# A change to a kernel

A Trainium2 kernel in raw Bass. Each change is traced through the code before it is run; then its result is given, and at the end why.

## The inputs

From the reference program:

~~~python
D_MODEL = 1024
BATCH = 1
SEQ = 256
DEPTH = 2
PLE_DIM = 256
NORM_EPS = 1e-6
MASK_VALUE = -1e30
SWA_Q_HEADS = 8
SWA_KV_HEADS = 2
SWA_HEAD_DIM = 64
SWA_WINDOW = 128
ROT_DIM = SWA_HEAD_DIM // 4
ROPE_THETA = 500000.0
GLA_HEADS = 4
GLA_DK = 64
GLA_DV = 128
GLA_GATE_RANK = 16
GLA_GATE_NORM = 16.0
GLA_CHUNK = 64
GDN_HEADS = 4
GDN_DK = 128
GDN_DV = 128
GDN_CONV = 4
GDN_CHUNK = 64
N_BRANCH = 3
N_GROUPS = 4
EXPERTS_PER_GROUP = 8
N_EXPERTS = N_GROUPS * EXPERTS_PER_GROUP
EXPERT_FF = 512
TOP_K = 2
MOE_BLOCK = 128
SWA_Q = SWA_Q_HEADS * SWA_HEAD_DIM
SWA_KV = SWA_KV_HEADS * SWA_HEAD_DIM
GLA_K = GLA_HEADS * GLA_DK
GLA_V = GLA_HEADS * GLA_DV
GDN_K = GDN_HEADS * GDN_DK
GDN_V = GDN_HEADS * GDN_DV
GDN_QKV = 2 * GDN_K + GDN_V
IN_SPLITS = (SWA_Q, SWA_KV, SWA_KV,
             GLA_K, GLA_K, GLA_V, GLA_GATE_RANK, GLA_V,
             GDN_QKV, GDN_HEADS, GDN_HEADS, GDN_V,
             N_BRANCH * D_MODEL)
IN_DIM = sum(IN_SPLITS)
~~~

The reference program's inputs, by name, type and shape:

~~~text
x: float32 [1, 256, 1024]
p: float32 [2, 1, 256, 256]
positions: int32 [1, 256]
attn_norm: float32 [2, 1024]
w_in: float32 [2, 1024, 7448]
q_norm: float32 [2, 64]
k_norm: float32 [2, 64]
sinks: float32 [2, 8]
gla_wa2: float32 [2, 16, 256]
gla_ba: float32 [2, 256]
gla_norm: float32 [2, 128]
gdn_conv: float32 [2, 4, 1536]
gdn_a_log: float32 [2, 4]
gdn_dt_bias: float32 [2, 4]
gdn_norm: float32 [2, 128]
w_br_a: float32 [2, 512, 1024]
w_br_b: float32 [2, 512, 1024]
w_br_c: float32 [2, 512, 1024]
w_o: float32 [2, 1024, 1024]
ffn_norm: float32 [2, 1024]
w_coarse: float32 [2, 1024, 4]
b_coarse: float32 [2, 4]
w_fine: float32 [2, 1024, 32]
b_fine: float32 [2, 32]
w_gate_e: float32 [2, 32, 1024, 512]
w_up_e: float32 [2, 32, 1024, 512]
w_down_e: float32 [2, 32, 512, 1024]
ple_norm: float32 [2, 1024]
w_ple_gate: float32 [2, 1024, 1024]
w_ple: float32 [2, 256, 1024]
~~~

## The kernel

This version passes the check below. Parts that the changes do not touch are left out, as marked.

~~~python
from contextlib import ExitStack
import numpy as np
import concourse.bass as bass
from concourse import mybir
F32 = mybir.dt.float32
I32 = mybir.dt.int32
ALU = mybir.AluOpType
ACT = mybir.ActivationFunctionType
AX = mybir.AxisListType
P = 128
D = 1024
SEQ = 256
T = SEQ // P
# ... lines 14 to 20 left out
H = 4
# ... lines 22 to 60 left out
BASE = 8
# ... lines 62 to 64 left out
def _tables():
# ... lines 66 to 72 left out
    t["base"] = _s // BASE == _c // BASE
    t["base_at"] = _s % BASE == np.arange(BASE)[None, :]
# ... lines 75 to 121 left out
def _build(nc, a, ctx):
# ... lines 123 to 140 left out
    work = sb("work", [P, 3 * SLOT + 16384])
# ... lines 142 to 157 left out
    A = Arena(work[:, 3 * SLOT:])
    scratch = Arena(work[:, 0:3 * SLOT])
    def table(name):
        o, n = TABLE_AT[name]
        return tab[:, o:o + n]
# ... lines 163 to 168 left out
    ident = table("ident")
    causal, after = table("causal"), table("after")
    ct = A.take(T, 1536)
# ... lines 172 to 191 left out
    spread = base_flat[:, 0:512].rearrange("p (m r c) -> p m r c", m=T * H, r=BASE)
    base_c, Xc, base_t = [base_flat[:, 512 + 64 * i:576 + 64 * i].rearrange("p (m c) -> p m c", m=T * H)
# ... lines 194 to 588 left out
    def _(pool):
# ... lines 590 to 592 left out
        for L in range(L_N):
# ... lines 594 to 596 left out
            for l, b in enumerate(LEVELS):
                for t in range(T):
# ... lines 599 to 602 left out
                    pool.tensor_tensor(lower[:, t], AT[:, t],
                                       table(f"level{b}").unsqueeze(1).broadcast_to([P, 4, P]),
# ... lines 605 to 610 left out
    def _(pe):
# ... lines 612 to 616 left out
        for L in range(L_N):
# ... lines 618 to 687 left out
            for t in range(T):
                last = mm(ps[:, 6, SEQ + 8 * t:SEQ + 8 * (t + 1)], beta_parts[:, t * P:(t + 1) * P], table("stack8"),
# ... lines 690 to 699 left out
            for t in range(T):
                for i, m in enumerate((causal, after, table("chunk0"), table("chunk1"))):
# ... lines 702 to 704 left out
            pe.wait_ge(s_ct.sem, s_ct.at(L, 3))
            gB = tmpA.rearrange("p t (h s) -> p t h s", h=H)
            for t in range(T):
                for hh in range(H):
                    last = mm(ps[:, 2 + t, hh * P:(hh + 1) * P], gB[:, t, hh, :], causal, start=True, stop=True)
                last.then_inc(s_Gr_p.sem, 1)
            def c_transposes(i, src, b, ready):
                ready()
                for t in range(T):
                    for hh in range(H):
                        last = tr(ps[:, b + t, hh * P:(hh + 1) * P], src[:, t, hh * P:(hh + 1) * P], ident)
                last.then_inc(s_trc_p.sem, 1)
            def k_ready():
                pe.wait_ge(s_kqn.sem, L + 1)
                pe.wait_ge(s_pj_act.sem, s_pj_act.at(L, 1))
                pe.wait_ge(s_G.sem, s_G.at(L, 2))
            c_transposes(0, ct[:, :, 512:1024], 6, k_ready)
            def kb_ready():
                pe.wait_ge(s_kb.sem, L + 1)
                pe.wait_ge(s_pj_dve.sem, s_pj_dve.at(L, 2))
            c_transposes(1, tmpk, 4, kb_ready)
            need(J_AKV)
            pe.wait_ge(s_pj_act.sem, s_pj_act.at(L, 1))
            token_major(J_AKV, 0, 0, 0, 512)
            def q_ready():
                pe.wait_ge(s_trc.sem, s_trc.at(L, 1))
            c_transposes(2, ct[:, :, 0:512], 6, q_ready)
            token_major(J_AKV, 1, 1, 0, 512).then_inc(s_static_used.sem, 1)
            for t in range(T):
                pe.wait_ge(s_trc.sem, s_trc.at(L, 2))
                pe.wait_ge(s_dm.sem, s_dm.at(L, t + 1))
                for hh in range(H):
                    last = mm(ps[:, 2 + t, hh * P:(hh + 1) * P], kT_c[:, hh, t * P:(t + 1) * P],
                              kbT_c[:, hh, t * P:(t + 1) * P], start=True, stop=True)
                last.then_inc(s_A_p.sem, 1)
            for t in range(T):
                pe.wait_ge(s_trc.sem, s_trc.at(L, 3))
                for hh in range(H):
                    last = mm(ps[:, 4 + t, hh * P:(hh + 1) * P], kT_c[:, hh, t * P:(t + 1) * P],
                              qT_c[:, hh, t * P:(t + 1) * P], start=True, stop=True)
                last.then_inc(s_at_p.sem, 1)
            def qd_ready():
                pe.wait_ge(s_qd.sem, L + 1)
            def repeat_base():
                pe.wait_ge(s_rows.sem, L + 1)
                mm(ps[:, 2, :], table("base"), base_flat[:, 0:512], start=True, stop=True).then_inc(s_base_p.sem, 1)
            units = [(J_BK, 0), (J_BK, 1), (J_AQ, 0), (J_AQ, 1)]
            def unit(i, halfway=lambda: None):
                j, t = units[i]
                if t == 0:
                    need(j)
                    pe.wait_ge(s_pj_act.sem, s_pj_act.at(L, 2 + i // 2))
                last = token_major(j, t, t, 0, 512, halfway=halfway)
                if t == 1:
                    last.then_inc(s_static_used.sem, 1)
            def turn(i):
                for t in range(T):
                    pe.wait_ge(s_XT.sem, s_XT.at(L, 2 * i + t + 1))
                    if i == 0:
                        pe.wait_ge(s_trc.sem, s_trc.at(L, 4))
                    for hh in range(H):
                        last = tr(ps[:, 6 + t, hh * P:(hh + 1) * P], XT[:, t, hh, :], ident)
                    last.then_inc(s_Xt_p.sem, 1)
            def level(l):
                for t in range(T):
                    pe.wait_ge(s_lv.sem, s_lv.at(L, 2 * l + t + 1))
                    pe.wait_ge(s_X.sem, s_X.at(L, 2 * l + t + 1))
                    for hh in range(H):
                        last = mm(ps[:, 2 + t, hh * P:(hh + 1) * P], lower[:, t, hh, :], X[:, t, hh, :],
                                  start=True, stop=True)
                    last.then_inc(s_P_p.sem, 1)
                for t in range(T):
                    pe.wait_ge(s_P.sem, s_P.at(L, 2 * l + t + 1))
                    if l == 0:
                        pe.wait_ge(s_at.sem, s_at.at(L, t + 1))
                    for hh in range(H):
                        last = mm(ps[:, 4 + t, hh * P:(hh + 1) * P], Pm[:, t, hh, :],
                                  XT[:, t, hh, :], start=True, stop=True)
                    if l == 1:
                        for hh in range(H):
# ... lines 785 to 794 stand in the diff
            unit(3)
            level(1)
            pe.wait_ge(s_pj_act.sem, s_pj_act.at(L, 4))
            for t in range(T):
                mm(ps[:, 0, t * 256:(t + 1) * 256], lr_parts[:, t * P:(t + 1) * P], wa2[:, :],
                   start=True, stop=False)
                last = mm(ps[:, 0, t * 256:(t + 1) * 256], table("ones")[0:1, :], ba_b[:, :],
                          start=False, stop=True)
            last.then_inc(s_z.sem, 1)
            level(2)
            for t in range(T):
                pe.wait_ge(s_X.sem, s_X.at(L, 2 * len(LEVELS) + t + 1))
                for hh in range(H):
                    mm(ps[:, 2 + t, hh * P:(hh + 1) * P], kg[:, t, hh * P:(hh + 1) * P], XT[:, t, hh, :],
                       start=True, stop=True)
                for hh in range(H):
                    last = mm(ps[:, 4 + t, hh * P:(hh + 1) * P], XT[:, t, hh, :],
                              ct[:, t, 1024 + hh * P:1024 + (hh + 1) * P], start=True, stop=True)
                last.then_inc(s_wu_p.sem, 1)
            def scan(n, meanwhile=lambda: None):
                t, r = n // 2, CHUNK * (n % 2)
                if n:
                    pe.wait_ge(s_S.sem, s_S.at(L, n))
                    m = CHUNK if r == 0 else P
                    for hh in range(H):
                        last = mm(ps[0:m, 6, hh * P:(hh + 1) * P], wT[:, hh, t * P:t * P + m], Sc[:, hh, :],
                                  start=True, stop=True)
                    last.then_inc(s_ws.sem, 1)
                if n:
                    for hh in range(H):
                        mm(ps[r:r + CHUNK, 2 + t, hh * P:(hh + 1) * P], qdT_c[:, hh, t * P + r:t * P + r + CHUNK],
                           Sc[:, hh, :], start=(hh == 0), stop=(hh == H - 1), skip_group_check=True)
                meanwhile()
                pe.wait_ge(s_vn.sem, s_vn.at(L, n + 1))
                if n < 3:
                    for hh in range(H):
                        last = mm(ps[:, 7, hh * P:(hh + 1) * P], kd[r:r + CHUNK, t, hh * P:(hh + 1) * P],
                                  vnew[r:r + CHUNK, t, hh * P:(hh + 1) * P], start=True, stop=True)
                    last.then_inc(s_ds.sem, 1)
                if r:
                    for half in range(2):
                        o = CHUNK * half
                        for hh in range(H):
                            last = mm(ps[o:o + CHUNK, 2 + t, hh * P:(hh + 1) * P], attG[:, t, hh, o:o + CHUNK],
                                      vnew[:, t, hh * P:(hh + 1) * P],
                                      start=(t == 0 and half == 0 and hh == 0), stop=(hh == H - 1), skip_group_check=True)
                    last.then_inc(s_oc.sem, 1)
            def gla_state_product(n):
                t, r = n // 2, CHUNK * (n % 2)
                b = 1 - n % 2
                if n == 2:
                    pe.wait_ge(s_Sb.sem, s_Sb.at(L, 1))
                for g in range(2):
                    last = mm(ps[:, b, g * 256:(g + 1) * 256], kdb[r:r + CHUNK, t, g * P:(g + 1) * P],
                              bt[r:r + CHUNK, t, 512 + g * 256:512 + (g + 1) * 256], start=True, stop=True)
                last.then_inc(s_du_p.sem, 1)
            scan(0)
            pe.wait_ge(s_wu.sem, s_wu.at(L, 2))
            pe.wait_ge(s_lar.sem, L + 1)
            for t in range(T):
                mm(ps[:, 0, t * 256:(t + 1) * 256], causal, la[:, t, :], start=True, stop=True)
            for t in range(T):
                mm(ps[:, 1, t * 256:(t + 1) * 256], after, la[:, t, :], start=True, stop=True)
            for t in range(T):
                for g in range(2):
                    for n in range(2):
                        o = 4 * g + 2 * t + n
                        last = mm(ps[:, 4, o:o + 1], la[:, t, g * P:(g + 1) * P],
                                  table("chunk0" if n == 0 else "chunk1")[:, 0:1], start=True, stop=True)
            last.then_inc(s_b_p.sem, 1)
            scan(1)
            pe.wait_ge(s_qke.sem, L + 1)
            for i, src in enumerate((qe, ke)):
                for g in range(2):
                    for t in range(T):
                        last = tr(ps[:, 4 + i, (2 * g + t) * P:(2 * g + t + 1) * P], src[:, t, g * P:(g + 1) * P], ident)
            last.then_inc(s_trb_p.sem, 1)
            gla_state_product(0)
            scan(2)
            gla_state_product(1)
# ... lines 875 to 1040 left out
            mm(ps[:, 5, 0:E], table("before"), chosen[:, 0, :], start=True, stop=True)
            mm(ps[:, 5, E:2 * E], table("before"), chosen[:, 1, :], start=True, stop=False)
            mm(ps[:, 5, E:2 * E], table("ones"), chosen[:, 0, :], start=False, stop=True)
            mm(ps[:, 5, 2 * E:3 * E], table("ones"), chosen[:, 0, :], start=True, stop=False)
            mm(ps[:, 5, 2 * E:3 * E], table("ones"), chosen[:, 1, :], start=False, stop=True).then_inc(s_pos_p.sem, 1)
# ... lines 1046 to 1210 left out
    def _(act):
        def fn(*args, **kw):
            return nc.scalar.activation(*args, **kw)
        eps, one = table("eps"), table("one")
# ... lines 1215 to 1223 left out
        for L in range(L_N):
            def rms_of_x(n, tiles=range(T)):
                for t in tiles:
# ... lines 1227 to 1237 left out
                    else:
                        fn(rms[:, t:t + 1], ss[:, t:t + 1], ACT.Sqrt, scale=4.0 / D, bias=table("eps4")
# ... lines 1240 to 1245 left out
            for g in range(3):
# ... lines 1247 to 1254 left out
                fn(ct[:, :, g * 512:(g + 1) * 512], ps[:, 2:4, :], ACT.Copy, scale=0.5
# ... lines 1256 to 1329 left out
            def o_norm(n):
# ... lines 1331 to 1336 left out
                fn(rmso[:, n], sso[:, n], ACT.Sqrt, scale=4.0 / P, bias=table("eps4")).then_inc(s_onr.sem, 1)
# ... lines 1338 to 1442 left out
    def _(dve):
        v = nc.vector
        tt, ts, stt = v.tensor_tensor, v.tensor_scalar, v.scalar_tensor_tensor
        def over(ap, shape):
            return ap.broadcast_to(shape)
# ... lines 1448 to 1485 left out
        for L in range(L_N):
# ... lines 1487 to 1514 left out
                dve.wait_ge(s_static_used.sem, chunk_used(L, J_CQ + g))
                if g:
                    dve.wait_ge(s_ct_p.sem, s_ct_p.at(L, g))
                src = ps[:, b:b + 2, :].rearrange("p a (m n) -> p (a m) n", m=2)
                for d in range(4):
                    for m in range(4):
                        w = taps[:, 4 * g + m, 3 - d:4 - d]
                        if d == 0:
                            last = ts(conv_y[:, m, :], src[:, m, :], w, None, ALU.mult)
                        else:
                            last = stt(out=conv_y[:, m, d:], in0=src[:, m, 0:SEQ - d], scalar=w,
                                       in1=conv_y[:, m, d:], op0=ALU.mult, op1=ALU.add)
                    if d < 3:
                        dve.drain()
                last.then_inc(s_conv_y.sem, 1)
                dve.wait_ge(s_conv_e.sem, s_conv_e.at(L, g + 1))
                twice_gated(conv_y, conv_e, conv_y).then_inc(s_conv_s.sem, 1)
            conv(0)
            conv(1)
            conv(2)
            dve.wait_ge(s_gexp.sem, s_gexp.at(L, 1))
            twice_gated(cg, cg, ps[:, 4:6, :]).then_inc(s_pj_dve.sem, 1)
            dve.wait_ge(s_beta_e.sem, s_beta_e.at(L, 2))
            tt(gdec, ba[:, :, 4:8], over(row("dt_bias").unsqueeze(1), [P, T, H]), ALU.add)
            ts(beta, beta, 1.0, 0.5, ALU.add, ALU.mult)
            dve.drain()
            stt(out=gabs, in0=gdec, scalar=-1.0, in1=gdec, op0=ALU.mult, op1=ALU.max).then_inc(s_g.sem, 1)
            dve.wait_ge(s_beta_e.sem, s_beta_e.at(L, 3))
            stt(out=gdec, in0=gdec, scalar=0.0, in1=gabs, op0=ALU.max, op1=ALU.add).then_inc(s_g.sem, 1)
            dve.wait_ge(s_g.sem, s_g.at(L, 2))
            stt(out=gdec, in0=gdec, scalar=-1.0, in1=over(nea.unsqueeze(1), [P, T, H]), op0=ALU.mult,
                op1=ALU.mult).then_inc(s_g.sem, 1)
            dve.wait_ge(s_g.sem, s_g.at(L, 3))
            v.tensor_copy(tmpA.rearrange("p t (h s) -> p t h s", h=H), over(gdec.unsqueeze(3), [P, T, H, P])
                          ).then_inc(s_g.sem, 1)
            def heads(ap):
                return ap.rearrange("p t (h n) -> p t h n", n=P)
            dve.wait_ge(s_ct.sem, s_ct.at(L, 3))
            for i in range(2):
                tt(kg, ct[:, :, i * 512:(i + 1) * 512], ct[:, :, i * 512:(i + 1) * 512], ALU.mult)
                dve.drain()
                last = v.tensor_reduce(ssq[:, :, 4 * i:4 * i + 4], heads(kg), AX.X, ALU.add)
                if i == 0:
                    dve.drain()
            last.then_inc(s_nsq.sem, 1)
            dve.wait_ge(s_nr.sem, L + 1)
            v.reciprocal(ssq, ssq)
            dve.drain()
            ts(ssq[:, :, 0:4], ssq[:, :, 0:4], float(128 ** -0.5), None, ALU.mult)
            dve.drain()
            qc, kc, vc = ct[:, :, 0:512], ct[:, :, 512:1024], ct[:, :, 1024:1536]
            def by_head(out, in0, scale, **kw):
                return tt(heads(out), heads(in0), over(scale.unsqueeze(3), [P, T, H, P]), ALU.mult)
            by_head(kc, kc, ssq[:, :, 4:8])
            by_head(qc, qc, ssq[:, :, 0:4]).then_inc(s_kqn.sem, 1)
            dve.drain()
            by_head(tmpk, kc, beta).then_inc(s_kb.sem, 1)
            by_head(vc, vc, beta)
            dve.wait_ge(s_gexp.sem, s_gexp.at(L, 2))
            twice_gated(br, br, ps[:, 4:6, :]).then_inc(s_pj_dve.sem, 1)
            dve.wait_ge(s_G.sem, s_G.at(L, 2))
            dve.wait_ge(s_att.sem, 16 * (L + 1))
            for t in range(T):
                dve.wait_ge(s_Gr_p.sem, s_Gr_p.at(L, t + 1))
                tt(decT[:, t], ps[:, 2 + t, :].rearrange("p (h n) -> p h n", h=H),
                   over(table("not_causal_big").unsqueeze(1), [P, 4, P]), ALU.subtract).then_inc(s_dm.sem, 1)
            tt(betaG, beta, expG[:, :, 0, :], ALU.mult)
            dve.drain()
            by_head(kg, kc, betaG)
            by_head(kd, kc, expG[:, :, 1, :])
            for t in range(T):
                dve.wait_ge(s_dec.sem, s_dec.at(L, t + 1))
                dve.wait_ge(s_A_p.sem, s_A_p.at(L, t + 1))
                tt(AT[:, t], ps[:, 2 + t, :].rearrange("p (h n) -> p h n", h=H), decT[:, t], ALU.mult
                   ).then_inc(s_A.sem, 1)
            dve.drain()
            base = over(table("base").unsqueeze(1), [P, 4, P])
            for t in range(T):
                tt(X[:, t], AT[:, t], base, ALU.mult)
            dve.drain()
            for t in range(T):
                v.tensor_reduce(base_c[:, 4 * t:4 * t + 4, :], X[:, t].rearrange("p h (b c) -> p h c b", c=BASE),
                                AX.X, ALU.add)
            dve.drain()
            every = [P, T * H, BASE, BASE]
            tt(spread, over(base_c.unsqueeze(2), every), over(table("base_at").unsqueeze(1).unsqueeze(3), every),
               ALU.mult).then_inc(s_rows.sem, 1)
            v.tensor_copy(Xc, over(table("base_at").unsqueeze(1), [P, T * H, BASE]))
            dve.wait_ge(s_trc_p.sem, s_trc_p.at(L, 3))
            by_head(qc, qc, expG[:, :, 0, :]).then_inc(s_qd.sem, 1)
            for t in range(T):
                dve.wait_ge(s_at_p.sem, s_at_p.at(L, t + 1))
                tt(attG[:, t], ps[:, 4 + t, :].rearrange("p (h n) -> p h n", h=H), decT[:, t], ALU.mult
                   ).then_inc(s_at.sem, 1)
            def heads_of(bank):
                return ps[:, bank, :].rearrange("p (h n) -> p h n", h=H)
            def gla_log_a():
                dve.wait_ge(s_z.sem, s_z.at(L, 1))
                v.tensor_copy(la.rearrange("p t n -> p (t n)"), ps[:, 0, :])
                dve.drain()
                stt(out=zab, in0=la, scalar=-1.0, in1=la, op0=ALU.mult, op1=ALU.max).then_inc(s_z.sem, 1)
            dve.wait_ge(s_base_p.sem, L + 1)
            spread_rows = ps[:, 2, :].rearrange("p (m r c) -> p m r c", m=T * H, r=BASE)
            for m in range(BASE - 1):
                rest = [P, T * H, BASE - 1 - m]
                tt(base_t[:, :, m + 1:], spread_rows[:, :, m, m + 1:], over(Xc[:, :, m:m + 1], rest), ALU.mult)
                dve.drain()
                tt(Xc[:, :, m + 1:], Xc[:, :, m + 1:], base_t[:, :, m + 1:], ALU.subtract)
                dve.drain()
            blocks = [P, 4, P // BASE, BASE]
            for t in range(T):
                tt(XT[:, t].rearrange("p h (b c) -> p h b c", c=BASE), over(Xc[:, 4 * t:4 * t + 4].unsqueeze(2), blocks),
                   over(table("base").rearrange("p (b c) -> p b c", c=BASE).unsqueeze(1), blocks), ALU.mult
                   ).then_inc(s_XT.sem, 1)
            def take_turned(i):
                for t in range(T):
                    dve.wait_ge(s_Xt_p.sem, s_Xt_p.at(L, 2 * i + t + 1))
                    v.tensor_copy(X[:, t], heads_of(6 + t)).then_inc(s_X.sem, 1)
                dve.drain()
            take_turned(0)
            for l in range(len(LEVELS)):
                if l == 2:
                    gla_log_a()
                for t in range(T):
                    dve.wait_ge(s_D_p.sem, s_D_p.at(L, 2 * l + t + 1))
                    if l == 1:
                        tt(X[:, t], X[:, t], heads_of(6 + t), ALU.subtract)
                    last = tt(XT[:, t], XT[:, t], heads_of(4 + t), ALU.subtract)
                    last.then_inc((s_XT if l == 0 else s_X).sem, 1)
                if l == 0:
                    take_turned(1)
                dve.drain()
            def scan_v(n):
                t, r = n // 2, CHUNK * (n % 2)
                rs = slice(r, r + CHUNK)
                if n == 0:
                    dve.wait_ge(s_wu_p.sem, s_wu_p.at(L, 1))
                    v.tensor_copy(vnew[rs, t, :], ps[rs, 4, :]).then_inc(s_vn.sem, 1)
                else:
                    dve.wait_ge(s_ws.sem, s_ws.at(L, n))
                    tt(vnew[rs, t, :], u[rs, t, :], ps[rs, 6, :], ALU.subtract).then_inc(s_vn.sem, 1)
            def scan_S(n):
                t = n // 2
                dve.wait_ge(s_ds.sem, s_ds.at(L, n + 1))
                new = ps[:, 7, :].rearrange("p (h n) -> p h n", h=H)
                if n == 0:
                    v.tensor_copy(Sc, new).then_inc(s_S.sem, 1)
                else:
                    tt(Sc, Sc, over(expG[:, t, 2 + n % 2, :].unsqueeze(2), [P, H, P]), ALU.mult)
                    dve.drain()
                    tt(Sc, Sc, new, ALU.add).then_inc(s_S.sem, 1)
                dve.drain()
            diag = over(table("pair_diag").unsqueeze(1), [P, 2, 256])
            def gla_state(n):
                t = n // 2
                dve.wait_ge(s_du_p.sem, s_du_p.at(L, n + 1))
                new = ps[:, 1 - n % 2, :].rearrange("p (g n) -> p g n", g=2)
                if n == 0:
                    tt(Sb[:, 0], new, diag, ALU.mult).then_inc(s_Sb.sem, 1)
                else:
                    tt(dum, new, diag, ALU.mult)
                    dve.drain()
                    for g in range(2):
                        last = stt(out=Sb[:, n, g, :], in0=Sb[:, n - 1, g, :], scalar=decB[:, g, t, n % 2:n % 2 + 1],
                                   in1=dum[:, g, :], op0=ALU.mult, op1=ALU.add)
                    last.then_inc(s_Sb.sem, 1)
                dve.drain()
            scan_v(0)
            dve.wait_ge(s_la.sem, s_la.at(L, 1))
            stt(out=la, in0=la, scalar=0.0, in1=zab, op0=ALU.min, op1=ALU.subtract).then_inc(s_la.sem, 1)
            dve.wait_ge(s_la.sem, s_la.at(L, 2))
# ... lines 1686 to 1755 left out
            for odd in range(2):
                last = stt(out=scores[:, odd:HEADS_A:2, 0:P], in0=ps[:, 4 + odd, :].rearrange("p (h n) -> p h n", n=P),
                           scalar=sc, in1=over(table("swa0").unsqueeze(1), [P, 4, P]), op0=ALU.mult, op1=ALU.add)
# ... lines 1759 to 1762 left out
            for odd, b in enumerate((6, 4)):
                last = stt(out=scores[:, odd:HEADS_A:2, P:3 * P],
                           in0=ps[:, b:b + 2, :].rearrange("p a (h n) -> p (a h) n", n=SEQ), scalar=sc,
                           in1=over(table("swa1").unsqueeze(1), [P, 4, SEQ]), op0=ALU.mult, op1=ALU.add)
# ... lines 1767 to 1817 left out
            for t in range(T):
                stt(out=oh_g[:, t, :], in0=gl[:, t, :], scalar=gmx[:, t:t + 1], in1=table("desc4"), op0=ALU.is_equal,
# ... lines 1820 to 1840 left out
            experts_iota = over(table("iota32").unsqueeze(1), [P, T, E])
# ... lines 1842 to 1851 left out
            def select(dst, at):
                for t in range(T):
                    last = tt(dst[:, t], over(uq[:, t, bass.ds(at, TILES)].unsqueeze(2), [P, TILES, CAP]),
                              over(table("place").unsqueeze(1), [P, TILES, CAP]), ALU.is_equal)
                return last
            select(sel, 0).then_inc(s_sel0.sem, 1)
            iota = table("iota32")
# ... lines 1859 to 2037 left out
~~~

## The check

Each version is built for the chip and then run in the instruction-level simulator with its race detector on. The run must end, and the outputs must be finite and agree with the reference within bounds. A version can fail by a data race, a semaphore race, a deadlock, NaN or inf, wrong values, a read of memory that it has not written, or a refusal by the build. The simulator fills memory that was never written with NaN and refuses most reads of bytes that still belong to an earlier tile.

## Change 1, to the kernel above

~~~diff
--- before.py
+++ after.py
@@ -785,10 +785,8 @@
                             last = mm(ps[:, 6 + t, hh * P:(hh + 1) * P], XT[:, t, hh, :],
                                       Pm[:, t, hh, :], start=True, stop=True)
                     last.then_inc(s_D_p.sem, 1)
-            def after_first_half():
-                c_transposes(3, ct[:, :, 0:512], 6, qd_ready)
-                repeat_base()
-            unit(0, after_first_half)
+            unit(0, repeat_base)
+            c_transposes(3, ct[:, :, 0:512], 6, qd_ready)
             unit(1, lambda: turn(0))
             level(0)
             unit(2, lambda: turn(1))
~~~

### Trace

1. The single hunk removes `after_first_half`, which ran `c_transposes(3, ct[:, :, 0:512], 6, qd_ready)` and then `repeat_base()` in the middle of `unit(0)`.
 - Now `repeat_base` alone is the halfway call of `unit(0)`, and the transposes follow the whole of `unit(0)`.
 - Touched: PSUM banks 0, 2, 6 and 7; `ct` columns 0:512; `base_flat`; semaphores s_rows, s_base_p, s_qd, s_trc_p, s_trc. No shape changes and no wait is deleted.

2. The new TensorE order is: at products (s_at_p 1, 2), first half of `unit(0)`, wait s_rows L+1, base matmul to bank 2, second half of `unit(0)`, wait s_qd L+1, 8 transposes to banks 6 and 7, s_trc_p 4, then `unit(1, turn(0))`.
 - The 8 transposes carry one increment, so s_trc_p still reaches 4 in this layer.

3. Can s_rows arrive? VectorE increments it on the `spread` multiply. Ahead of that stand waits on s_dec and s_A_p, the latter incremented by TensorE before the at loop. Nothing there needs s_qd or trc_p 4, so the wait resolves.

4. Can s_qd arrive afterwards? VectorE waits `s_trc_p.at(L, 3)`, fed by `c_transposes(2, ...)`, then runs `by_head(qc, ...)` with s_qd. It comes before VectorE's wait for s_base_p, and TensorE has issued the third transposes long before. There is no cycle in either order.

5. Could ScalarE order block it? `unit(0)` waits s_pj_act 2 at its start in both versions, hence before the fourth transposes in both. `unit(2)` needs s_pj_act 3, and `turn(0)` needs s_trc 4; both still come after the fourth transposes. The ScalarE body is left out here, but no wait on TensorE has moved ahead of an increment it formerly followed except s_rows, whose producer is VectorE (step 3).

6. Bank 2 under the earlier matmul: its former contents are the A products, read by `tt(AT[:, t], ps[:, 2 + t, :]...)`. A `dve.drain()` follows, then X, drain, reduce, drain, and s_rows on `spread`. Both reads have ended when s_rows is seen. The matmul is start=True over all 512 columns and disturbs no other open group: the halfway point of `unit(0)` uses bank 0.

7. Is `base_flat` complete? Columns 0:512 are written by the instruction that carries s_rows. VectorE's later writes to Xc and base_t start at columns 576 and 640, so they do not meet the matmul's operand. Level 0 next writes bank 2 after an s_X wait, and s_X 1 comes after all seven reads of spread_rows.

8. Banks 6 and 7: the at loop waited s_trc 3 before `unit(0)`, covering the third evacuation. The fourth write follows that, and `turn(0)` waits s_trc 4 before reusing them. VectorE's reads of 6 and 7 in `take_turned` need s_Xt_p, which TensorE gives after the transposes.

9. What did s_base_p imply before? MATMULs complete in program order, so s_base_p formerly also said that the fourth transposes had read `ct[:, :, 0:512]`. Now it does not. After `dve.wait_ge(s_base_p.sem, L + 1)` VectorE writes base_t, Xc, then XT, possibly while TensorE is still in `unit(0)` or the transposes. Does one of those share bytes with the q columns?
 - base_t and Xc lie in base_flat. Xc and columns 0:512 are already written before `by_head(qc, qc, ...)` reads its source, so base_flat sharing q would have destroyed q already; base_t is 64 columns in the same tensor.
 - XT is first written after s_base_p and has T*512 elements per partition, the size of the q part. Its allocation is in lines left out, so its address cannot be tested. No printed line places it in ct.

10. X is first written after the A reads and before q is scaled, so X cannot be the q part. Its rewrite in `take_turned` waits s_Xt_p, which lies after the transposes on TensorE. The Pm, wT and u writers depend on level products, also later on TensorE.

11. The transposes read the scaled q: s_qd sits on that write itself, and `qd_ready` still waits on it. `ident` is a constant. qdT_c's first printed reader is `scan`, after `turn(0)` waited s_trc 4.

12. Weighing: the printed waits cover bank reuse, operand readiness and progress. The riskiest access is the base matmul moved ahead, closed by `pe.wait_ge(s_rows.sem, L + 1)`. The remaining doubt is an unseen overlap of XT with the q columns, which would be a data race. The printed lines do not show one, so the forecast is that the version passes.

Verdict before the run: it passes the check (chance of passing: 77 in 100).

### Result

The version failed with a data race.

~~~text
RaceCondition: Single-core race (core 0)
READ(work) without proper synchronization with prior op WRITE(work) which is DVE instruction #111, but this READ is only synchronized with DVE instructions through #110.
Prior Instruction I-6302 : DVE TensorCopy out=[dt.float32@work_set+8768:[[28864, 128], [1, 64]]] in=[dt.float32@tab_set+1255:[[2535, 128], [0, 8], [1, 8]]] 
Current Instruction I-6310 : DVE TensorTensor wait:S[base_blocks_repeated]>=1 out=[dt.float32@work_set+8833:[[28864, 128], [8, 8], [1, 7]]] in=[dt.float32@ps_set+1025:[[4096, 128], [64, 8], [1, 7]], dt.float32@work_set+8768:[[28864, 128], [8, 8], [0, 7]]] op=AluOpType.mult 
~~~

## Trying a fix

The message sets VectorE's write of Xc, `v.tensor_copy(Xc, ...)` (instruction #111, I-6302, offset 8768), against the first multiply into `base_t` (I-6310), which reads Xc there after its wait on base_blocks_repeated. That wait covers VectorE only through #110, the `spread` multiply that carries s_rows. Before the change, `c_transposes(3, ...)` ran `qd_ready` ahead of `repeat_base()`, so s_base_p also implied s_qd, whose producer `by_head(qc, ...)` follows the copy. The line `unit(0, repeat_base)` leaves s_rows as the newest VectorE signal behind s_base_p, and no drain stands between the copy and the multiply. A repair must order Xc before that read. Placing the copy before `spread` puts it under s_rows and keeps the early matmul; a drain before the loop would also serve, but adds an instruction.

~~~diff
--- before.py
+++ after.py
@@ -1596,7 +1596,7 @@
             dve.drain()
             every = [P, T * H, BASE, BASE]
+            v.tensor_copy(Xc, over(table("base_at").unsqueeze(1), [P, T * H, BASE]))
             tt(spread, over(base_c.unsqueeze(2), every), over(table("base_at").unsqueeze(1).unsqueeze(3), every),
                ALU.mult).then_inc(s_rows.sem, 1)
-            v.tensor_copy(Xc, over(table("base_at").unsqueeze(1), [P, T * H, BASE]))
             dve.wait_ge(s_trc_p.sem, s_trc_p.at(L, 3))
             by_head(qc, qc, expG[:, :, 0, :]).then_inc(s_qd.sem, 1)
~~~

The copy becomes the instruction before `spread`, so s_rows, the base matmul and s_base_p order it before the first read. Xc occupies columns apart from `base_c` and `spread`, reads only a table, and still follows the drain after the reduction. No count or space total changes. The first drain in the loop covers later VectorE accesses. The remaining risk is an unseen overlap of XT with the q columns, whose transposes s_base_p no longer covers. Chance of passing: 90 in 100.

The patched version passed the check.

The pass confirms that the check accepts the copy ahead of `spread` as covered by s_rows, and it shows no second fault, so the forecast's doubt about XT did not materialise here; the patched version was not run on a chip. The patch cures the fault and keeps the early matmul. One order is new: `spread`, and the base matmul behind it, now follow the copy.

## Why change 1 failed

The rule comes from the message: a VectorE read needs a drain, or a semaphore that covers the write, even when VectorE itself wrote the bytes. Before the change the wait in `qd_ready` supplied that cover. On a chip harm is unlikely: three VectorE instructions lie between, and the Trainium skill's Vector engine page reports that one intervening operation removed the stale read. That is a measurement, not a guarantee.

The trace in hindsight. Step 9 asked the right question, "What did s_base_p imply before?", and answered only with TensorE's reads of `ct`. It missed that the same signal carried `pe.wait_ge(s_qd.sem, L + 1)` back to VectorE. It then said "Xc and columns 0:512 are already written before `by_head(qc, qc, ...)` reads its source", taking issue order on VectorE as completion.

Step 7 looked at `Xc` only as a possible overlap with the matmul's operand, and not as an operand of the first multiply after the wait on s_base_p. The loop's own drains between dependent operations were the printed hint that such a read needs a covering wait or an explicit drain.

Step 12 rested its pass on `pe.wait_ge(s_rows.sem, L + 1)`, which protects the matmul but, in the failing version, not VectorE's read of `Xc` after the wait on s_base_p. In the patched version the same wait covers both.

To carry over. When a signalling instruction moves ahead of a wait, list what its semaphore used to prove by way of that wait, including the consumer engine's own earlier writes that no drain or other covering wait separates from their reads.
